# A change to a kernel

A Trainium2 kernel in raw Bass. Each change is traced through the code before it is run; then its result is given, and at the end why.

## The inputs

From the reference program:

~~~python
D_MODEL = 1024
BATCH = 1
SEQ = 256
DEPTH = 2
N_MIXERS = 2
N_SSM_LAYERS = (DEPTH + 1) // 2
N_ATT_LAYERS = DEPTH // 2
SSM_WIDTH = D_MODEL // 2
SSM_CH = 16
SSM_GROUPS = SSM_WIDTH // SSM_CH
SSM_STATE = 64
DT_MIN, DT_MAX = 1e-3, 1e-1
HEAD_DIM = 64
N_HEADS = D_MODEL // HEAD_DIM
N_KV_HEADS = N_HEADS // 4
KV_GROUP = N_HEADS // N_KV_HEADS
IDX_HEADS = max(4, D_MODEL // 128)
IDX_DIM = 64
TOPK_MAX = 256
Q_BLOCK = 128
ROPE_THETA = 10000.0
ATT_SPLITS = (N_HEADS * HEAD_DIM, N_KV_HEADS * HEAD_DIM, N_KV_HEADS * HEAD_DIM,
              IDX_HEADS * IDX_DIM, IDX_DIM, IDX_HEADS)
ATT_IN_COLS = sum(ATT_SPLITS)
D_FF = 4 * D_MODEL
NORM_EPS = 1e-6
DEPTH_2 = 1
SSD_EXPAND = 2
D_INNER = SSD_EXPAND * D_MODEL
SSD_HEAD_DIM = 64
SSD_HEADS = D_INNER // SSD_HEAD_DIM
SSD_GROUPS = 8
D_STATE = 128
SSD_CONV = 4
SSD_CHUNK = 128
SSD_CONV_DIM = D_INNER + 2 * SSD_GROUPS * D_STATE
SSD_NORM_GROUP = D_INNER // SSD_GROUPS
ATTN_WINDOWS = (128, 512, 2048)
ATTN_BLOCK = 128
def setup_inputs(seed=0):
    out = dict(first_inputs(seed))
    for name, value in second_inputs(seed + 1).items():
        if name != "x":
            out[name + "_2"] = value
    return out
def setup_inputs(seed=0):
    import zlib
    import numpy as np
    out = dict(_drawn_inputs(seed))
    spreads = {}
    factors = {'ssm_lam_re': 49.958,
     'norm1_g_2': 2.832,
     'ssd_conv_b_2': 8.0,
     'd_skip_2': 21.654,
     'ssd_norm_g_2': 4.318,
     'q_norm_g_2': 8.0,
     'k_norm_g_2': 8.0,
     'norm2_g_2': 3.214,
     'ffn_conv_b_2': 8.0}
    for name, (base, spread) in spreads.items():
        noise = np.random.default_rng([zlib.crc32(name.encode()), seed]).standard_normal(out[name].shape)
        drawn = base * np.exp(spread * noise) if base else spread * noise
        out[name] = __import__('jax').numpy.asarray(drawn.astype(out[name].dtype))
    for name, factor in factors.items():
        out[name] = (out[name] * factor).astype(out[name].dtype)
    return out
~~~

## The kernel

This version passes the check below. Parts that the changes do not touch are left out, as marked.

~~~python
import concourse.bass as bass
from concourse import mybir
from contextlib import ExitStack
import numpy as np
F32 = mybir.dt.float32
F32R = mybir.dt.float32r
BF16 = mybir.dt.bfloat16
I32 = mybir.dt.int32
ALU = mybir.AluOpType
ACT = mybir.ActivationFunctionType
AXIS = mybir.AxisListType
P = 128
# ... lines 13 to 55 left out
P_ATT, P_B2, P_SSD, P_WOUT2 = 37, 82, 111, 143
class Ring:
    def __init__(self):
        self.n, self.uses, self.off = 0, [0] * 4, 0
    def next(self):
        s, k, n = self.n % 4, self.uses[self.n % 4] + self.off, self.n + self.off * 4
        self.n += 1
        self.uses[s] += 1
        return s, k, n
    def enter(self, i, per_slot):
        self.off, self.per = i * per_slot, per_slot
    def leave(self, turns):
        self.off = 0
        self.n += 4 * self.per * (turns - 1)
        self.uses = [u + self.per * (turns - 1) for u in self.uses]
class Steps:
# ... lines 72 to 77 left out
    def enter(self, i, per):
        self.off, self.start, self.per = i * per, self.n, per
    def leave(self, turns):
        assert self.n - self.start == self.per, (self.n - self.start, self.per)
        self.n += self.per * (turns - 1)
        self.off = 0
def build(nc, ins, out):
    ctx = ExitStack()
    with ctx:
# ... lines 87 to 89 left out
        def S(name):
            if name not in sems:
                sems[name] = ctx.enter_context(nc.semaphore(name))
            return sems[name]
        raw = sb("raw", [P, 2, 2, 1024])
        HI = sb("HI", [P, 4, 2048], F32R)
        LO = sb("LO", [P, 4, 2048], F32R)
# ... lines 97 to 240 left out
        def _(sp):
            ring = Ring()
            def load(a, b, shape):
                first = ring.n < 2
                s, _, piece = ring.next()
                rows_k, n = shape
                for part, src in zip("ab", (a, b)):
                    if not first:
                        sp.wait_ge(S(f"lo_{part}"), piece - 1)
                    dst = raw[:, s % 2, "ab".index(part), 0:rows_k * n]
                    sp.dma_start(dst.rearrange("p (k n) -> p k n", n=n), src).then_inc(S(f"loaded_{part}{s % 2}"), 16)
            def up(w, c0):
                cs = bass.ds(c0, 256)
                load(w[:, 0:4, cs], w[:, 4:8, cs], (4, 256))
            def chunk4(w, c0):
                for kk in (0, 4):
                    cs = bass.ds(c0, 512)
                    load(w[:, kk:kk + 2, cs], w[:, kk + 2:kk + 4, cs], (2, 512))
# ... lines 259 to 278 left out
            def mlp(layer):
                up(w1[layer], 0)
                with sp.Fori(0, (MC - 2) // 2) as i:
                    ring.enter(i, 1)
# ... lines 283 to 286 left out
                ring.leave((MC - 2) // 2)
# ... lines 288 to 315 left out
            with sp.Fori(0, 3) as i:
                ring.enter(i, 2)
                ssd_step(i * 2 + 2, True)
                ssd_step(i * 2 + 3, True)
            ring.leave(3)
# ... lines 321 to 330 left out
            with sp.Fori(0, (FC - 2) // 2) as i:
                ring.enter(i, 1)
# ... lines 333 to 336 left out
            ring.leave((FC - 2) // 2)
# ... lines 338 to 346 left out
        def size(n):
            if n >= P_WOUT2 + 4:
                m = n - P_WOUT2 - 4
                return 1024 if m == 2 * FC - 2 or (m % 2 == 1 and m > 1) else 2048
            return SMALL.get(n, 2048)
        def low_part(eng, tensor_tensor, ring, part, n):
            s, _, piece = ring.next()
            m = n // 2
            cs = slice(0, m) if part == "a" else slice(m, n)
            eng.wait_ge(S(f"hi_{part}"), piece + 1)
            tensor_tensor(LO[:, s, cs], raw[:, s % 2, "ab".index(part), 0:m], HI[:, s, cs].bitcast(F32),
                          ALU.subtract).then_inc(S(f"lo_{part}"), 1)
        def rotate(eng, link, work, x, heads, tb, outs):
            r1, r2 = (work[:, u, 0:heads * HD].rearrange("p (a d) -> p a d", d=HD) for u in range(2))
            eng.tensor_tensor(r1, x, cosT[:, tb, :].unsqueeze(1).to_broadcast([P, heads, HD]), ALU.mult)
            eng.tensor_tensor(r2[:, :, 0:32], x[:, :, 32:64], sinT[:, tb, 0:32].unsqueeze(1).to_broadcast([P, heads, 32]),
                              ALU.mult)
            link(eng.tensor_tensor(r2[:, :, 32:64], x[:, :, 0:32],
                                   sinT[:, tb, 32:64].unsqueeze(1).to_broadcast([P, heads, 32]), ALU.mult))
            for o in outs:
                last = eng.tensor_tensor(o, r1, r2, ALU.add)
            return last
        def heads_of(t, tb, c0, heads):
            return t[:, tb, c0:c0 + heads * HD].rearrange("p (a d) -> p a d", d=HD)
        def doubled(tb, c0, heads):
            v = roped[:, tb, c0:c0 + heads * 2 * HD].rearrange("p (a u d) -> p a u d", u=2, d=HD)
            return [v[:, :, u, :] for u in range(2)]
        @block.gpsimd
        def _(pool):
            ring = Ring()
            steps = Steps(pool, S("pool_step"))
            G = nc.gpsimd
            nc.gpsimd.memset(ones[:, :], 1.0)
            steps.link(G.memset(half[:, :], -0.5))
            def row_rstd(e):
                for tb in range(TB):
                    cs = slice(tb, tb + 1)
                    pool.wait_ge(S("ssq_ready"), 2 * (TB * e + tb) + 2)
                    steps.link(G.tensor_scalar(nv[:, cs], ssq[:, tb, 0:1], ssq[:, tb, 1:2], EPS, ALU.add, ALU.add))
                    G.tensor_tensor(rstd[:, cs], nv[:, cs], half[:, cs], ALU.pow).then_inc(S("rstd_ready"), 1)
            def upto(n):
                while ring.n <= n:
                    low_part(pool, nc.gpsimd.tensor_tensor, ring, "b", size(ring.n))
            def loop(turns, per, first):
                with pool.Fori(0, turns) as i:
                    ring.enter(i, per)
                    for j in range(4 * per):
                        low_part(pool, nc.gpsimd.tensor_tensor, ring, "b", size(first + j))
                ring.leave(turns)
            G.memset(w5[:, :, :, :], 0.0)
            G.memset(cq5[:, :, :, :], 0.0).then_inc(S("zero5_ready"), 1)
            row_rstd(0)
            upto(1)
            pool.wait_ge(S("kk_psum"), 1)
            for k in range(3):
                G.memset(m5[32 * k:32 * k + 32, :, 0:32 * (3 - k)], 0.0).then_inc(S("m5_zero"), 1)
                pool.wait_ge(S("m5_zero"), k + 1)
            pool.wait_ge(S("mag5_ready"), 1)
            pool.wait_ge(S("q5_ready"), 1)
            G.memset(mag4[:, :, 0:1], 0.0)
            G.tensor_copy(mag4[:, :, 1:NC], sm5[:, 10, :].unsqueeze(2).to_broadcast([P, ST, NC - 1]))\
                .then_inc(S("mag4_ready"), 1)
            upto(3)
            upto(4)
            upto(6)
            row_rstd(1)
            row_rstd(2)
            upto(8)
            upto(5)
            loop(7, 1, 9)
            upto(P_ATT + 1)
            row_rstd(3)
            row_rstd(4)
            upto(P_ATT + 7)
            for c in range(2):
                pool.wait_ge(S("pj_read"), 3 + c)
                for tb in range(TB):
                    rotate(G, steps.link, rope_q, heads_of(pj, tb, c * 512, 8), 8, tb, [heads_of(roped, tb, c * 512, 8)])\
                        .then_inc(S("q_roped"), 1)
                    pool.wait_ge(S("q_roped"), TB * c + tb + 1)
                upto(P_ATT + 8)
            upto(P_ATT + 14)
            row_rstd(5)
            row_rstd(6)
            upto(P_ATT + 16)
            loop(7, 1, P_ATT + 17)
            upto(P_B2 + 1)
# ... lines 434 to 445 stand in the diff
            loop(9, 1, P_WOUT2 + 9)
            upto(P_WOUT2 + 4 + 43)
        def bank2(c):
            return 2 * ((c + (c > 0)) % 2)
        def last2(c):
            return P_B2 + 2 * c + 1 + (c > 0)
        @block.tensor
        def _(pe):
            ring = Ring()
            mm = nc.tensor.matmul
            def arrived():
                s, _, piece = ring.next()
                pe.wait_ge(S("lo_a"), piece + 1)
                pe.wait_ge(S("lo_b"), piece + 1)
                return s
            def used(ins):
                ins.then_inc(S("piece_done"), 1)
            def three(o, lh, ll, rh, rl, start, stop, skip=False):
                mm(o, lh, rh, start=start, stop=False, skip_group_check=skip)
                mm(o, lh, rl, start=False, stop=False, skip_group_check=skip)
                return mm(o, ll, rh, start=False, stop=stop, skip_group_check=skip)
            def ch_major(s, bank, paired=False, norm=None):
                for j in range(2):
                    for k in range(KD):
                        w = (j * KD + k) * P if paired else k * 256 + j * P
                        if norm is not None and j == 0:
                            xT_wait(norm, 1, k)
                        last = three(wk[:, bank, j * SEQ:(j + 1) * SEQ], HI[:, s, w:w + P], LO[:, s, w:w + P],
                                     XH[:, k, :], XL[:, k, :], k == 0, k == KD - 1)
                return last
            def tok_major(s, outs, k0, kt, n, start, stop, norm=None):
                for tb in range(TB):
                    for k in range(kt):
                        ts = slice(tb * P, (tb + 1) * P)
                        if norm is not None:
                            xT_wait(norm, tb, k0 + k)
                        if n < P and k % 4 == 0:
                            keep_busy(accf[:, 1536:2048], 1)
                        last = three(outs(tb), XH[:, k0 + k, ts], XL[:, k0 + k, ts], HI[:, s, k * n:(k + 1) * n],
                                     LO[:, s, k * n:(k + 1) * n], start and k == 0, stop and k == kt - 1)
                return last
            def keep_busy(o, n):
                for _ in range(n):
                    mm(o, zero_bf[:, 0:P], zero_bf[:, :], start=True, stop=True, skip_group_check=True)
            def clear_acc():
                for q in range(4):
                    mm(accf[:, q * 512:(q + 1) * 512], zero_bf[:, 0:P], zero_bf[:, :], start=True, stop=False,
                       skip_group_check=True)
            def down(s, tiles, last_group, kt=2, first=False, norm=None):
                for tb in range(TB):
                    ts = slice(tb * P, (tb + 1) * P)
                    for kk in range(kt):
                        xh, xl = tiles(kk)
                        if norm is not None:
                            xT_wait(norm[0], tb, norm[1] + kk)
                        stop = last_group and kk == kt - 1
                        for lhs, w, begin, end in ((xh, HI, first and kk == 0, False), (xh, LO, False, False),
                                                   (xl, HI, False, stop)):
                            for n in range(2):
                                c = kk * 1024 + n * 512
                                last = mm(acc[:, tb, n * 512:(n + 1) * 512], lhs[:, ts], w[:, s, c:c + 512],
                                          start=begin, stop=end, skip_group_check=True)
                    if last_group and tb == 0:
                        last.then_inc(S("acc_first"), 1)
                return last
            def norm_transpose(n, meanwhile=0, between=0):
                keep_busy(wk[:, 3, :], meanwhile)
                for q in range(4):
                    tb, b = q // 2, q % 2
                    if q == 2:
                        keep_busy(wk[:, 3, :], between)
                    pe.wait_ge(S("y_ready"), 4 * n + q + 1)
                    for kk in range(4):
                        k = 4 * b + kk
                        last = nc.tensor.transpose(wk[:, q, kk * P:(kk + 1) * P], y[:, tb, k * P:(k + 1) * P], ident)
                    last.then_inc(S("xT_psum"), 1)
            def xT_wait(n, tb, k):
                if k % 4 == 0:
                    pe.wait_ge(S("xT_lo"), 4 * n + 2 * tb + k // 4 + 1)
            def by_halves(o, row):
# ... lines 526 to 584 left out
            def glu(s, k):
                pe.wait_ge(S("z_lo"), k // 2 + 1)
                for b in range(2):
                    for j in range(2):
                        w = k * 512 + (2 * b + j) * P
                        last = three(wk[:, b, j * SEQ:(j + 1) * SEQ], HI[:, s, w:w + P], LO[:, s, w:w + P],
# ... lines 591 to 633 left out
            def mlp(layer):
# ... lines 635 to 653 left out
                with pe.Fori(0, MC // 2 - 2) as i:
                    ring.enter(i, 1)
                    turn(i * 2 + 2)
                ring.leave(MC // 2 - 2)
# ... lines 658 to 662 left out
            def proj1(e, part):
                if e >= 2 and part == 0:
                    pe.wait_ge(S("pj_read"), e - 1)
                s = arrived()
                used(tok_major(s, lambda tb: wk[:, 2 * (e % 2) + tb, :], 4 * part, 4, 512, part == 0, part == 1,
# ... lines 668 to 677 left out
            def index(job):
                tb, h0, nh = IJOBS[job]
                if job >= 2:
                    pe.wait_ge(S("rel_read"), job - 1)
                K = P * (tb + 1)
                for b in range(nh):
                    hd = h0 + 2 * b
                    hs = slice(64 * (hd % 2), 64 * (hd % 2) + 64)
                    o = 1024 + (job % 2) * 512 + b * K
                    last = mm(accf[:, o:o + K], qiT[hs, hd // 2, tb * P:(tb + 1) * P], kiT[hs, 0:K], start=True, stop=True)
                last.then_inc(S("rel_psum"), 1)
# ... lines 689 to 699 left out
            index(0)
            index(1)
            proj1(3, 0)
            index(2)
            index(3)
            proj1(3, 1)
            index(4)
            index(5)
# ... lines 708 to 720 left out
            def scores1(n):
# ... lines 722 to 728 left out
                for b in range(nh):
                    hd = h0 + 2 * b
                    hs = slice(64 * (hd % 2), 64 * (hd % 2) + 64)
# ... lines 732 to 786 left out
            for c in range(9):
# ... lines 788 to 795 left out
                for part in range(2):
                    s = arrived()
                    used(tok_major(s, lambda tb: wk[:, bank2(c) + tb, :], 4 * part, 4, 512, part == 0, part == 1,
# ... lines 799 to 810 left out
            def gate_half(c, tb):
# ... lines 812 to 816 left out
                for k in range(KD):
                    ts = slice(tb * P, (tb + 1) * P)
                    last = three(accf[:, 1536 + tb * 256:1536 + (tb + 1) * 256], XH[:, k, ts], XL[:, k, ts],
                                 HI[:, s, k * 256:(k + 1) * 256], LO[:, s, k * 256:(k + 1) * 256], k == 0, k == KD - 1)
# ... lines 821 to 826 left out
            def scores2(n):
# ... lines 828 to 831 left out
                hs = slice(64 * (hd % 2), 64 * (hd % 2) + 64)
# ... lines 833 to 915 left out
            def heads_out(g):
                for m in range(4):
# ... lines 918 to 920 left out
                    ps = slice(64 * (m % 2), 64 * (m % 2) + 64)
# ... lines 922 to 931 left out
            def ssd_step(g, par, ssd, fin):
                if ssd:
# ... lines 934 to 936 left out
                if ssd:
                    decay_rows(g, par, 0)
                    if fin:
# ... lines 940 to 944 left out
                if ssd:
                    decay_rows(g, par, 1)
                if fin:
                    pe.wait_ge(S("X_read"), g)
                    group_sum(g)
                if ssd:
                    decay_rows(g, par, 2)
                    decay_rows(g, par, 3)
                    if fin:
# ... lines 954 to 958 left out
                if fin:
                    group_out(g, par)
                if ssd:
# ... lines 962 to 964 left out
            with pe.Fori(0, 3) as i:
                ring.enter(i, 2)
                ssd_step(i * 2 + 2, 0, True, True)
                ssd_step(i * 2 + 3, 1, True, True)
            ring.leave(3)
# ... lines 970 to 1010 left out
            with pe.Fori(0, (FC - 2) // 4 - 1) as i:
                ring.enter(i, 2)
                four_turns(i * 4 + 4)
            ring.leave((FC - 2) // 4 - 1)
# ... lines 1015 to 1017 left out
        def _(act):
            ring = Ring()
            steps = Steps(act, S("act_step"))
# ... lines 1021 to 1030 left out
            def hi_next():
                m = size(ring.n) // 2
                s, k, n = ring.next()
                if not isinstance(n, int) or n >= 4:
                    act.wait_ge(S("piece_done"), n - 3)
                for j, part in enumerate("ab"):
                    act.wait_ge(S(f"loaded_{part}{s % 2}"), k * 32 + (16 * (s // 2) + 16))
                    A(HI[:, s, j * m:(j + 1) * m], raw[:, s % 2, j, 0:m], ACT.Copy).then_inc(S(f"hi_{part}"), 1)
            def hi_to(n):
                while ring.n <= n:
# ... lines 1041 to 1111 left out
            for r in range(2):
                ct = accf[:, 512 + r * 512:1024 + r * 512].rearrange("p (i n) -> p i n", n=32)
                A(ct5[:, r, :, :], ct, ACT.Copy)
                for par in range(2):
                    ps = slice(64 * par, 64 * par + 64)
# ... lines 1117 to 1144 left out
            for b in range(2):
# ... lines 1146 to 1151 left out
                steps.link(last)
# ... lines 1153 to 1167 left out
            def mlp(layer, first):
# ... lines 1169 to 1171 left out
                def hidden(c, par, piece):
                    done(piece)
# ... lines 1174 to 1181 left out
                def turn(c, piece):
                    hi_next()
                    hidden(c + 1, 1, piece)
                    hi_next()
                    hi_next()
                    hidden(c + 2, 0, piece + 2)
                    hi_next()
                turn(0, first + 1)
                with act.Fori(0, MC // 2 - 2) as i:
                    ring.enter(i, 1)
                    turn(i * 2 + 2, i * 4 + (first + 5))
                ring.leave(MC // 2 - 2)
# ... lines 1194 to 1244 left out
            def exps1(n):
# ... lines 1246 to 1250 left out
                for b in range(nh):
                    ks = slice(b * K, (b + 1) * K)
# ... lines 1253 to 1258 left out
            def o1_high(n):
# ... lines 1260 to 1262 left out
                hs = slice(64 * (h0 % 2), 64 * (h0 % 2) + 64)
# ... lines 1264 to 1353 left out
            hi_to(P_SSD + 1)
            act.wait_ge(S("merged_attn"), 1)
            hi_to(P_SSD + 2)
# ... lines 1357 to 1376 left out
            def ssd_step(g, par, piece, ssd, fin):
                if fin:
                    hi_next()
                done(piece)
                if fin:
# ... lines 1382 to 1386 left out
                if ssd:
                    bc_tanh(g)
                if fin:
                    y_squares(g, par)
                hi_next()
                if ssd:
                    act.wait_ge(S("gp_ready"), g)
                    decays(g, par, 0)
                done(piece + 1)
                if ssd:
# ... lines 1397 to 1399 left out
                if ssd:
# ... lines 1401 to 1403 left out
                if fin:
                    y_high(g, par)
                done(piece + 2)
                if ssd:
# ... lines 1408 to 1412 left out
                if ssd:
                    act.wait_ge(S("xsc_ready"), g)
                A(xtanh[:, :, :], xconv[:, :, :], ACT.Tanh).then_inc(S("xtanh_ready"), 1)
            ssd_step(0, 0, P_SSD, False, False)
            ssd_step(1, 1, P_SSD + 3, True, False)
            with act.Fori(0, 3) as i:
                ring.enter(i, 2)
                ssd_step(i * 2 + 2, 0, i * 8 + (P_SSD + 6), True, True)
                ssd_step(i * 2 + 3, 1, i * 8 + (P_SSD + 10), True, True)
            ring.leave(3)
# ... lines 1423 to 1435 left out
            hi_to(P_WOUT2 + 2)
            xT_high(5)
            first = P_WOUT2 + 4
# ... lines 1439 to 1469 left out
        def _(dve):
            ring = Ring()
            steps = Steps(dve, S("dve_step"))
            link = steps.link
            V = nc.vector
            TT, TS, STT = V.tensor_tensor, V.tensor_scalar, V.scalar_tensor_tensor
            def lo_next():
                low_part(dve, TT, ring, "a", size(ring.n))
            def lo_to(n):
                while ring.n <= n:
                    lo_next()
            def done(n):
                dve.wait_ge(S("piece_done"), n + 1)
            def rsqrt(v, t, r):
                link(TS(r.bitcast(I32), v.bitcast(I32), -0.5, 1597463007.0, ALU.mult, ALU.add))
                for _ in range(3):
# ... lines 1486 to 1497 left out
            def xT_low(n):
                for q in range(4):
                    tb, b = q // 2, q % 2
                    dve.wait_ge(S("xT_hi"), 4 * n + q + 1)
                    ks, ts = slice(4 * b, 4 * b + 4), slice(tb * P, (tb + 1) * P)
                    TT(XL[:, ks, ts], wk[:, q, :].rearrange("p (k t) -> p k t", k=4), XH[:, ks, ts].bitcast(F32),
                       ALU.subtract).then_inc(S("xT_lo"), 1)
# ... lines 1505 to 1528 left out
            link(TS(v5[3], v5[3], MAGIC, None, ALU.subtract))
# ... lines 1530 to 1539 left out
            link(TS(v5[13], v5[13], MAGIC, None, ALU.subtract))
# ... lines 1541 to 1546 left out
            link(TS(v5[15], v5[15], MAGIC, None, ALU.subtract))
            link(TS(v5[15], v5[15], 1.0 / 16384, None, ALU.mult))
            TT(v5[16], v5[14], v5[15], ALU.subtract)
            dve.wait_ge(S("sin5_ready"), 1)
            dve.wait_ge(S("mag5_ready"), 1)
            def times(o, a, b, shape, t, last=None):
# ... lines 1553 to 1557 left out
                TT(o[0], t[0], t[1], ALU.subtract)
# ... lines 1559 to 1564 left out
            TS(v5[3], pw5[:, 0, 1, :], 1.0, None, ALU.subtract)
# ... lines 1566 to 1575 left out
            link(TT(v5[8], v5[8], v5[13], ALU.subtract))
# ... lines 1577 to 1594 left out
            for r in range(2):
# ... lines 1596 to 1598 left out
                for par in range(2):
                    ps = slice(64 * par, 64 * par + 64)
                    last = TT(grid(w5[:, r, :, :])[ps, :, :, 16 * par:16 * par + 16], grid(btmp[a])[ps], grid(btmp[b])[ps],
                              ALU.subtract if r == 0 else ALU.add)
# ... lines 1603 to 1610 left out
            link(TS(e5[:, :, 2, :], e5[:, :, 2, :], MAGIC, None, ALU.subtract))
            link(TT(e5[:, :, 1, :], e5[:, :, 1, :], e5[:, :, 2, :], ALU.subtract))
# ... lines 1613 to 1617 left out
            for r in range(2):
# ... lines 1619 to 1622 left out
                for par in range(2):
                    ps = slice(64 * par, 64 * par + 64)
                    o = cq5[:, r, :, :].rearrange("p i (k n) -> p i k n", k=CL)[ps, :, :, 16 * par:16 * par + 16]
                    last = TT(o, grid(ctmp[0])[ps], grid(ctmp[1])[ps], ALU.add if r == 0 else ALU.subtract)
# ... lines 1627 to 1631 left out
            def scanned(q):
                dve.wait_ge(S("bu_psum"), q + 1)
                ps = slice(4 * q, 4 * q + 4)
# ... lines 1635 to 1640 left out
                link(TT(rb[:, 0:256], rb[:, 256:512], rb[:, 0:256], ALU.subtract))
# ... lines 1642 to 1646 left out
                TT(ra[:, 0:256], ra[:, 0:256], ra[:, 256:512], ALU.subtract)
                TT(rb[:, 0:256], rb[:, 0:256], rb[:, 256:512], ALU.add).then_inc(S("x5_ready"), 1)
            def z_low(b):
                bs = slice(2 * b, 2 * b + 2)
                dve.wait_ge(S("z_hi"), b + 1)
                TT(XL[:, bs, :], zf[:, bs, :], XH[:, bs, :].bitcast(F32), ALU.subtract).then_inc(S("z_lo"), 1)
            for q in range(4):
                scanned(q)
                if q in (0, 1):
                    lo_next()
# ... lines 1657 to 1661 left out
            for b in range(2):
                bs = slice(2 * b, 2 * b + 2)
                dve.wait_ge(S("gt5_ready"), b + 1)
                STT(z2f[:, bs, :], gt5[:, bs, :], 1.0, zf[:, bs, :], ALU.add, ALU.mult).then_inc(S("z2_ready"), 1)
            for b in range(2):
                dve.wait_ge(S("z2_hi"), b + 1)
                for n in range(2):
                    last = STT(XL[:, 4 + 2 * b + n, :].rearrange("p (c t) -> p c t", t=CL),
                               z2f[:, 2 * b + n, :].rearrange("p (t c) -> p c t", t=CL), 0.5,
                               XH[:, 4 + 2 * b + n, :].bitcast(F32).rearrange("p (c t) -> p c t", t=CL),
                               ALU.mult, ALU.subtract)
# ... lines 1673 to 1693 left out
            def mlp(layer, first):
# ... lines 1695 to 1697 left out
                def hidden(c, par):
# ... lines 1699 to 1701 left out
                    TT(HL[:, par, :, :], sq_b[:, par, :].rearrange("p (j t) -> p j t", j=2),
                       HH[:, par, :, :].bitcast(F32), ALU.subtract).then_inc(S("hid_lo"), 1)
                lo_to(first + 3)
                hidden(0, 0)
                with dve.Fori(0, (MC - 2) // 2) as i:
                    ring.enter(i, 1)
                    steps.enter(i, 2)
                    lo_next()
                    hidden(i * 2 + 1, 1)
                    lo_next()
                    lo_next()
                    hidden(i * 2 + 2, 0)
                    lo_next()
                ring.leave((MC - 2) // 2)
                steps.leave((MC - 2) // 2)
# ... lines 1717 to 1784 left out
            def o1_low(n):
# ... lines 1786 to 1788 left out
                ts = slice(tb * P, (tb + 1) * P)
                hs = slice(64 * (h0 % 2), 64 * (h0 % 2) + 64)
                TT(XL[hs, h0 // 2:h0 // 2 + nh, ts], accf[hs, o:o + nh * P].rearrange("p (a t) -> p a t", t=P),
                   XH[hs, h0 // 2:h0 // 2 + nh, ts].bitcast(F32), ALU.subtract).then_inc(S("o1_lo"), 1)
# ... lines 1793 to 1796 left out
            for n in range(N1 + 1):
                if n + 2 < N1:
                    largest1(n + 2)
                if n in (N1 - 2, N1 - 1):
                    lo_next()
# ... lines 1802 to 1878 left out
            def o2_low(j):
                hd, tb = JOBS2[2 * j + 1]
                ts = slice(tb * P, (tb + 1) * P)
                dve.wait_ge(S("o2_hi"), j + 1)
                TT(OL[:, hd // 2, ts], accf[:, 1024:1024 + P], OH[:, hd // 2, ts].bitcast(F32), ALU.subtract)\
                    .then_inc(S("o2_lo"), 1)
            N2 = len(JOBS2)
            masked2(0)
            masked2(1)
            normed2(0)
            for n in range(N2 + 1):
                if n + 1 < N2:
                    normed2(n + 1)
                if n + 2 < N2:
                    masked2(n + 2)
                if n >= 1 and n % 2 == 0:
                    o2_low(n // 2 - 1)
                if n < 14 and n % 2 == 0:
                    lo_to(P_B2 + 19 + n // 2 + 4)
            lo_to(P_SSD + 1)
            dve.wait_ge(S("gate_read"), 8)
            TS(yf, yf, 0.5, 0.5, ALU.mult, ALU.add)
            link(TS(g_ssd[:, :, :], g_ssd[:, :, :], 0.5, 0.5, ALU.mult, ALU.add))
            done(P_SSD - 1)
            for tb in range(TB):
                last = TT(y[:, tb, :], y[:, tb, :], acc[:, tb, :], ALU.mult)
            V.memset(xpad[:, :, 0:3], 0.0)
            V.memset(bcpad[:, :, 0:3], 0.0).then_inc(S("merged_attn"), 1)
            dve.wait_ge(S("merged_attn"), 1)
            lo_to(P_SSD + 2)
            def conv4(dst, src, taps, biases):
                for k in range(4):
                    for j in range(2):
                        o, x = dst[:, j, :], src[:, j, k:k + SEQ]
                        last = TS(o, x, taps[j][0], biases[j], ALU.mult, ALU.add) if k == 0 else \
                            STT(o, x, taps[j][k], o, ALU.mult, ALU.add)
                    if k < 3:
                        link(last)
                return last
            def one(v, at):
                return v[:, at:at + 1]
            def keys_silu(g, par):
                dve.wait_ge(S("btanh_ready"), g)
                STT(bcc[:, 1 - par, :, :], btanh[:, :, :], 1.0, bconv[:, :, :], ALU.add, ALU.mult)\
                    .then_inc(S("bcc_ready"), 1)
            def xs_dt(g, par):
                gpv = gp[:, 1 - par, :]
                dve.wait_ge(S("X_psum"), g)
                if not (isinstance(g, int) and g < 2):
                    dve.wait_ge(S("y_psum"), g - 1)
                for tb in range(TB):
                    last = TT(Xt[:, tb, :].rearrange("p (m d) -> p m d", m=4),
                              wk[:, 3, tb * SEQ:(tb + 1) * SEQ].rearrange("p (m d) -> p m d", m=4),
                              gpv[:, G_DT + 4 * tb:G_DT + 4 * tb + 4].unsqueeze(2).to_broadcast([P, 4, HD]), ALU.mult)
                last.then_inc(S("X_read"), 1)
            def group_mean(g):
                dve.wait_ge(S("gn_psum"), g - 1)
                TS(gv_[:, :], wk[:, 3, 0:SEQ], 1.0 / 256, EPS, ALU.mult, ALU.add).then_inc(S("gn_read"), 1)
            def group_norm(g, par):
                dve.wait_ge(S("gn_read"), g - 1)
                rsqrt(gv_[:, :], gt_[:, :], gr_[:, :])
                for j in range(2):
                    last = STT(yn[:, j, :], yz[:, par, j, :], one(gp[:, par, :], G_NG + j), gr_[:, :], ALU.mult, ALU.mult)
                last.then_inc(S("yn_ready"), 1)
                dve.wait_ge(S("yn_ready"), g - 1)
            def y_low(g, par):
                dve.wait_ge(S("Y_hi"), g - 1)
                TT(HL[:, par, :, :], yn[:, :, :], HH[:, par, :, :].bitcast(F32), ALU.subtract).then_inc(S("Y_lo"), 1)
            def decayed(g):
                dve.wait_ge(S("CB_psum"), g)
                V.tensor_copy(cbs[:, :], wk[:, 3, 0:384]).then_inc(S("CB_read"), 1)
                dve.wait_ge(S("CB_read"), g)
                for m in range(4):
                    dve.wait_ge(S("L_read"), g * 4 - 4 + m + 1)
                    TT(Lm[:, m, :], Lm[:, m, :], cbs[:, :], ALU.mult).then_inc(S("M_ready"), 1)
            def gated(g, par):
                u = 1 - par
                link(STT(zt[:, u, :, :], zt[:, u, :, :], 1.0, zc[:, u, :, :], ALU.add, ALU.mult))
                dve.wait_ge(S("y_psum"), g)
                for j in range(2):
                    last = STT(yz[:, u, j, :], xsc[:, u, j, :], one(gp[:, u, :], G_D + j), wk[:, 1, j * SEQ:(j + 1) * SEQ],
                               ALU.mult, ALU.add)
# ... lines 1961 to 1974 stand in the diff
                V.tensor_copy(gpn, gpall[:, bass.ds(g, 1), :].rearrange("p a n -> p (a n)")).then_inc(S("gp_ready"), 1)
                dve.wait_ge(S("gp_ready"), g + 1)
                if fin:
# ... lines 1978 to 1990 stand in the diff
                    gated(g, par)
                dve.wait_ge(S("bc_read"), g + 1)
                dve.wait_ge(S("xsc_ready"), g + 1)
# ... lines 1994 to 1999 stand in the diff
                steps.enter(i, 2 * (10 + 2 * 3 + 1))
                ssd_step(i * 2 + 2, 0, True, True)
                ssd_step(i * 2 + 3, 1, True, True)
            ring.leave(3)
            steps.leave(3)
            group_mean(SG)
            keys_silu(SG, 0)
            xs_dt(SG, 0)
            decayed(SG)
            gated(SG, 0)
            group_norm(SG, 0)
            group_mean(SG + 1)
            y_low(SG, 0)
            group_norm(SG + 1, 1)
            lo_next()
            y_low(SG + 1, 1)
            lo_to(P_WOUT2 + 1)
            for tb in range(TB):
                if tb == 0:
                    dve.wait_ge(S("acc_first"), 6)
                else:
                    done(P_WOUT2 - 1)
                for n in range(2):
                    last = TT(halves(g_ssd, tb, n), halves(g_ssd, tb, n), halves(acc, tb, n), ALU.mult)
                link(last)
                for n in range(2):
                    TT(halves(y, tb, n), halves(y, tb, n), halves(g_ssd, tb, n), ALU.add).then_inc(S("y_ready"), 1)
            xT_low(5)
            lo_to(P_WOUT2 + 2)
            first = P_WOUT2 + 4
            lo_to(first + 1)
            for tb in range(TB):
                if tb == 0:
                    dve.wait_ge(S("acc_first"), 7)
                else:
                    done(first - 1)
                for n in range(2):
                    TT(halves(h, tb, n), halves(h, tb, n), halves(acc, tb, n), ALU.add).then_inc(S("h_ready"), 1)
            pre(5, 9)
            xT_low(6)
            lo_to(first + 2)
            def down_piece(c):
                return first + min(2 * c + 3, 2 * FC - 1)
            def earlier_taps(c):
                dve.wait_ge(S("ftap_ready"), c + 1)
                for k in (1, 0):
                    for j in range(2):
                        o = fconv[:, c % 2, j, 2 - k:SEQ]
                        last = STT(o, wk[:, c % 4, j * SEQ:(j + 1) * SEQ - (2 - k)], fpall[:, c, 4 * j + k:4 * j + k + 1], o,
                                   ALU.mult, ALU.add)
                    if k == 1:
                        link(last)
                last.then_inc(S("fconv_ready"), 1)
            def gated_hidden(c):
                dve.wait_ge(S("ftanh_ready"), c + 1)
                link(STT(fhid[:, c % 2, :], ftanh[:, c % 2, :], 1.0, fconv[:, c % 2, 0, :], ALU.add, ALU.mult))
                TT(fhid[:, c % 2, :], fhid[:, c % 2, :], fconv[:, c % 2, 1, :], ALU.mult).then_inc(S("fh_ready"), 1)
            def hidden_low(c):
                dve.wait_ge(S("f_hi"), c + 1)
                TT(HL[:, c % 2, 0, :], fhid[:, c % 2, :], HH[:, c % 2, 0, :].bitcast(F32), ALU.subtract)\
                    .then_inc(S("f_lo"), 1)
            for c in range(FC):
                earlier_taps(c)
                lo_to(down_piece(c) - 1)
                gated_hidden(c)
                lo_to(down_piece(c))
                hidden_low(c)
            for tb in range(TB):
                if tb == 0:
                    dve.wait_ge(S("acc_first"), 8)
                else:
                    done(first + 2 * FC - 1)
                for n in range(2):
                    TT(halves(y, tb, n), halves(h, tb, n), halves(acc, tb, n), ALU.add).then_inc(S("out_ready"), 1)
def r128(ap):
    return ap.rearrange("(r c) -> r c", c=P)
def s5_loads(ins, rows, pair):
    return [
        (rows[R_LR:R_LR + 16, 0, :], ins["ssm_lam_re"][0].rearrange("(i q) s -> i (q s)", q=2)),
        (rows[R_LI:R_LI + 16, 0, :], ins["ssm_lam_im"][0].rearrange("(i q) s -> i (q s)", q=2)),
        (pair[:, 0:32], ins["ssm_log_dt"]),
# ... lines 2081 to 2087 left out
def late_loads(ins, rows, pair, alog, dtb, drow):
# ... lines 2089 to 2100 left out
    for at, name in ((R_QG, "q_norm_g_2"), (R_KG, "k_norm_g_2")):
        for part in range(2):
            loads.append((rows[at:at + 1, 2, 64 * part:64 * part + 64], ins[name]))
    return loads
def constants():
# ... lines 2106 to 2120 left out
    for b in range(TB):
        ts = slice(b * P, (b + 1) * P)
# ... lines 2123 to 2150 left out
~~~

## The check

Each version is built for the chip and then run in the instruction-level simulator with its race detector on. The run must end, and the outputs must be finite and agree with the reference within bounds. A version can fail by a data race, a semaphore race, a deadlock, NaN or inf, wrong values, a read of memory that it has not written, or a refusal by the build. The simulator fills memory that was never written with NaN and refuses most reads of bytes that still belong to an earlier tile.

## Change 1, to the kernel above

~~~diff
--- before.py
+++ after.py
@@ -434,12 +434,9 @@
             row_rstd(7)
             row_rstd(8)
             upto(P_SSD + 5)
-            with pool.Fori(0, 3) as i:
-                ring.enter(i, 2)
-                steps.enter(i, 0)
-                for j in range(8):
-                    low_part(pool, G.tensor_tensor, ring, "b", 2048)
-            ring.leave(3)
+            while ring.n <= P_WOUT2:
+                ring.next()
+            pool.wait_ge(S("lo_b"), P_WOUT2 + 1)
             upto(P_WOUT2 + 5)
             row_rstd(9)
             upto(P_WOUT2 + 8)
@@ -1961,14 +1958,21 @@
                 last.then_inc(S("y_read"), 1)
                 dve.wait_ge(S("y_read"), g)
                 TT(yz[:, u, :, :], yz[:, u, :, :], zt[:, u, :, :], ALU.mult).then_inc(S("yz_ready"), 1)
+            def lo_both():
+                s, _, piece = ring.next()
+                for part, cs in (("a", slice(0, 1024)), ("b", slice(1024, 2048))):
+                    dve.wait_ge(S(f"hi_{part}"), piece + 1)
+                    TT(LO[:, s, cs], raw[:, s % 2, "ab".index(part), :], HI[:, s, cs].bitcast(F32),
+                       ALU.subtract).then_inc(S(f"lo_{part}"), 1)
             def ssd_step(g, par, ssd, fin):
                 gpn = gp[:, par, :]
+                low = lo_both if ssd else lo_next
                 if fin:
-                    lo_next()
+                    low()
                 if ssd:
                     keys_silu(g, par)
                     xs_dt(g, par)
-                lo_next()
+                low()
                 if fin:
                     group_mean(g)
                     group_norm(g, par)
@@ -1978,13 +1982,13 @@
                     y_low(g, par)
                 if ssd:
                     decayed(g)
-                lo_next()
+                low()
                 dve.wait_ge(S("xs_read"), g + 1)
                 if ssd:
                     dve.wait_ge(S("xtanh_ready"), g)
                 conv4(xconv, xpad, [[one(gpn, G_WX + 2 * k + j) for k in range(4)] for j in range(2)],
                       [one(gpn, G_BX + j) for j in range(2)]).then_inc(S("xconv_ready"), 1)
-                lo_next()
+                low()
                 dve.wait_ge(S("xtanh_ready"), g + 1)
                 STT(xsc[:, par, :, :], xtanh[:, :, :], 1.0, xconv[:, :, :], ALU.add, ALU.mult).then_inc(S("xsc_ready"), 1)
                 if ssd:
@@ -1994,6 +1998,7 @@
                 conv4(bconv, bcpad, [[one(gpn, w + k) for k in range(4)] for w in (G_WB, G_WC)],
                       [one(gpn, b) for b in (G_BB, G_BC)]).then_inc(S("bconv_ready"), 1)
             ssd_step(0, 0, False, False)
+            dve.wait_ge(S("lo_b"), P_SSD + 6)
             ssd_step(1, 1, True, False)
             with dve.Fori(0, 3) as i:
                 ring.enter(i, 2)
~~~

### Trace

1. The hunks in order.
- Pool: the `Fori(0, 3)` of eight `low_part(..., "b", 2048)` is removed, with its `steps.enter(i, 0)`. In its place, `ring.next()` runs until `ring.n` exceeds P_WOUT2 (143), then there is a wait for `lo_b` >= 144.
- DVE: a new `lo_both` subtracts both halves of a piece. It touches `raw`, `HI`, `LO`, `hi_a`, `hi_b`, `lo_a`, `lo_b`.
- DVE `ssd_step`: `low` is `lo_both` if `ssd`, else `lo_next`. Four call sites change.
- DVE: `dve.wait_ge(S("lo_b"), P_SSD + 6)`, that is 117, sits between steps 0 and 1.

2. Which pieces does Pool skip? `upto(P_SSD + 5)` is `upto(116)`, which leaves `ring.n` = 117. The old loop made 8 calls, and `ring.leave(3)` added 4*2*2 = 16, so it covered 117..140 and left 141. `upto(P_WOUT2 + 5)` then did 141..148. The new `while ring.n <= 143` passes over 117..143 and leaves 144. So 27 pieces move, three more than the deleted loop held. DVE must supply exactly those 27.

3. Which pieces does DVE take with `lo_both`? `lo_to(P_SSD + 2)` leaves `ring.n` = 114. `ssd_step(0, 0, False, False)` has `fin` false, so three `low()` calls run as `lo_next`: 114, 115, 116, part a only. Pool still does part b of those. `ssd_step(1, 1, True, False)` makes three `lo_both` calls: 117, 118, 119. The loop body holds two steps of four calls. The first trip does 120..127, the middle trip 128..135, the last 136..143. That gives 3 + 24 = 27 pieces, 117..143, the skipped set exactly. After `leave(3)` DVE's ring stands at 144, and the `lo_next()` between the last two `y_low` calls does part a of 144. Pool's next `upto` begins at part b of 144. No piece is done twice or missed.

4. Slots inside the dynamic loop. `Ring.next` returns s = n % 4 and piece = n + off*4. The loop starts at 120, slot 0, and eight pieces per trip keep the slots fixed while off = 2i advances piece by 8i. In the middle trip the first piece is 120 + 8 = 128, slot 0; in the last trip the eighth is 127 + 16 = 143, slot 3. `raw` slot s % 2 follows the same parity as SP's `raw[:, s % 2, ...]`. The skipping on Pool only changes Python-side counters; `uses` stays balanced and `low_part` discards k anyway. Closed by `self.n += 4 * self.per * (turns - 1)`.

5. Are the fixed 1024-column halves right for all 27 pieces? The table `SMALL` is left out. The old Pool loop passed 2048 for 117..140, which fixes m = 1024 there. DVE's old loop took `size` at 120..127 and reused those instructions for 136..143, so 141..143 share the sizes of 125..127, already 2048. `lo_both` writes `LO[:, s, 0:1024]` and `LO[:, s, 1024:2048]`, reads all 1024 columns of each `raw` half and the same columns of `HI`. Shapes match at [128, 1024]. Both inputs are SBUF, full-partition, fp32 views starting in quadrant 0, and `LO` is the same F32R destination DVE already wrote through `low_part`. Legal operands.

6. Can `lo_b` be met by increments of two engines? Pool increments once for each of pieces 0..116, reaching 117. DVE waits for `lo_b` >= 117 before its first own increment, so all of Pool's increments are in. DVE then adds 27, reaching 144. Pool waits for 144 before it increments for piece 144. A PE wait of 118, or SP's wait of 118 for piece 119, can therefore be met only by DVE's subtract of piece 117; PE's wait of 145 only by Pool's for 144. Each handover is ordered, so no count mixes the two writers.

7. Is the data of part b ordered on the new engine? ACT's `hi_next` waits for `loaded_b` before reading `raw` and writing `HI`, and increments `hi_b` on that activation. `lo_both` waits for `hi_b` >= piece + 1. For 117 that is 118, which requires the activation of 117 to be complete and, before it, the DMA. Closed for read-after-write.

8. Could DVE overwrite `LO` while PE reads its old contents? Piece 117 uses slot 1, last used by 113. ACT waits for `piece_done` >= 117 - 3 = 114, meaning piece 113 is done, before it increments `hi_b` to 118. PE had itself waited for Pool's `lo_b` on 113, so Pool's old write is also ordered before. For Pool's return at 144, slot 0, ACT requires `piece_done` >= 141, so piece 140 is consumed before Pool overwrites DVE's half.

9. Could SP refill `raw` under the new read? For piece 119 it waits for `lo_b` >= 118, signalled by the subtract of piece 117, the previous user of that raw half. The increment rides on the `TT` itself and so marks completion. In the last trip piece 143 waits for 142, after piece 141. Closed by `sp.wait_ge(S(f"lo_{part}"), piece - 1)`.

10. Do the waits form a circle? At DVE's 117 wait, Pool needs `hi_b` >= 117. DVE has already passed `hi_a` >= 117 in its third `lo_next`, so ACT has begun piece 116. ACT's part b needs only `loaded_b`, and SP's load there needs `lo_b` >= 115 from Pool. Pool's `row_rstd(7)` and `row_rstd(8)` precede its pieces 84..116, which PE consumed in large part before the DVE could reach `done(P_SSD - 1)`, so they cannot hold Pool here.

11. Inside the loop, take piece 128. DVE waits for `hi_a` 129, then `hi_b` 129. ACT issues both halves in one `hi_next`, with only `loaded_b` between. SP's part b load waits for `lo_b` >= 127, from piece 126, earlier in DVE's program. No increment needed here lies later on DVE. PE already needed `lo_a` of the same piece, from this same program position. Pool's wait for 144 holds only pieces from 144 on and `row_rstd(9)`; DVE's loop names no Pool result for pieces 117..143. Progress holds.

12. Neighbours and counters. The two subtracts write disjoint columns and neither reads the other's result, so no same-engine dependency arises; the Trainium skill's VectorE page warns that the DRAIN does not make such a dependency safe, and none exists. `lo_both` calls no `link`, so `2 * (10 + 2 * 3 + 1)` and the assertion in `Steps.leave` are unchanged. The removed `steps.enter(i, 0)` had per 0 and no `leave`, so later `link` values on Pool do not shift: its offset was i*0.

13. Weighing. Coverage, sizes, data ordering, semaphore handover and progress all close. The riskiest new access is DVE's write and signal of part b at piece 117, next to Pool's last one at 116; `dve.wait_ge(S("lo_b"), P_SSD + 6)` orders the count and ACT's `act.wait_ge(S("piece_done"), n - 3)` protects the slot. The arithmetic is the same subtract on another engine, so the forecast is that the check passes.

Verdict before the run: it passes the check (chance of passing: 93 in 100).

### Result

The version passed the check. It also gave the right result on a Trainium2 chip.

## Why change 1 passed

A near version deadlocked:

~~~text
DeadlockException: Deadlock detected!
simulate(): machine quiescent with 43 timeline(s) still parked — deadlock:
  core 0 I-1024: parked on SemWait { wait: SyncWait { sync_type: semaphore, id: 113, ant_name: Some("lo_b"), wait_mode: sem_ge_imm, wait_value: Some(141), wait_reg: None }, receive_overhead_ns: 8 }
  core 0 I-10789: parked on SemWait { wait: SyncWait { sync_type: semaphore, id: 113, ant_name: Some("lo_b"), wait_mode: sem_ge_reg, wait_value: None, wait_reg: Some("SP_tmp_509") }, receive_overhead_ns: 0 }
[cut]
~~~

From that version to this one:

~~~diff
--- before.py
+++ after.py
@@ -435,7 +435,7 @@
             row_rstd(8)
             upto(P_SSD + 5)
-            while ring.n < P_WOUT2 - 2:
+            while ring.n <= P_WOUT2:
                 ring.next()
-            pool.wait_ge(S("lo_b"), P_WOUT2 - 2)
+            pool.wait_ge(S("lo_b"), P_WOUT2 + 1)
             upto(P_WOUT2 + 5)
             row_rstd(9)
@@ -1967,5 +1967,5 @@
             def ssd_step(g, par, ssd, fin):
                 gpn = gp[:, par, :]
-                low = lo_both if fin else lo_next
+                low = lo_both if ssd else lo_next
                 if fin:
                     low()
@@ -1999,6 +1999,6 @@
                       [one(gpn, b) for b in (G_BB, G_BC)]).then_inc(S("bconv_ready"), 1)
             ssd_step(0, 0, False, False)
+            dve.wait_ge(S("lo_b"), P_SSD + 6)
             ssd_step(1, 1, True, False)
-            dve.wait_ge(S("lo_b"), P_SSD + 6)
             with dve.Fori(0, 3) as i:
                 ring.enter(i, 2)
~~~

The easiest place to break was the split of part b between Pool and DVE, because `lo_b` is one running count. Here `low = lo_both if ssd else lo_next` makes step 1 produce part b of 117, 118 and 119, and the loop produces 120 to 143. That is 27 pieces, the set that `while ring.n <= P_WOUT2` skips. Pool's 117 increments plus 27 give 144, the value Pool then waits for.

The near version had `lo_both if fin`. Step 1 has `fin` False, so it made only part a of 117 to 119, while Pool skipped 117 to 140. Nothing made part b of those three. After Pool's last increment `lo_b` stood at 117, and PE needs 118 for piece 117. Even a completed DVE loop would give only 117 + 24 = 141, by shifted counts.

The message shows a park on `lo_b` at 141, which matches Pool's `P_WOUT2 - 2`. It also shows a register wait on `lo_b`, likely SP's in its loop; its piece is not printed.

The deciding rule comes from the code: every piece needs exactly one increment of `lo_b`. The move of `dve.wait_ge(S("lo_b"), P_SSD + 6)` before step 1 keeps Pool's increments ahead of DVE's new first one.

The trace in hindsight. The forecast was right. Steps 2 and 3 decided it: the skipped set and the `lo_both` set are both 117 to 143. Step 6 closed the handover, 117 + 27 = 144, with Pool returning only after that. Steps 8 and 9 recount correctly: piece 117 needs `piece_done` >= 114, and the load of 119 needs `lo_b` >= 118.

Step 5 worked around the left-out `SMALL` table by using the sizes of the old loops, and step 10 leaned partly on PE order that is not fully printed. The simulator pass settles progress there for the simulator, and the separate chip run gave the right result.

To carry over. When the production of numbered pieces moves from one engine to another under a shared counting semaphore, list the piece numbers that the old engine skips and those that the new one makes, prologue steps included. Check that the sets are equal and that each handover waits for the other engine's full count.
